# A change to a kernel

A Trainium2 kernel in raw Bass. Each change is traced through the code before it is run; then its result is given, and at the end why.

## The inputs

From the reference program:

~~~python
D_MODEL = 1024
BATCH = 1
SEQ = 2048
DEPTH = 1
GRID_W = 64
FNET_GROUPS = 4
FNET_GROUP_DIM = 128
FNET_WIDTH = FNET_GROUPS * FNET_GROUP_DIM
NA_HEADS = 8
NA_HEAD_DIM = 64
NA_WIDTH = NA_HEADS * NA_HEAD_DIM
NA_ROW_WIN = 8
NA_COL_WIN = 16
RPB_ROWS = 2 * NA_ROW_WIN - 1
RPB_COLS = 2 * NA_COL_WIN - 1
N_BRANCHES = 2
IN_WIDTH = FNET_WIDTH + 3 * NA_WIDTH + N_BRANCHES * D_MODEL
D_FF = 2816
CONV_W = 3
RMS_EPS = 1e-6
kernel_name = "fnet_natten_gated_hybrid_encoder"
_drawn_inputs = setup_inputs
def setup_inputs(seed: int = 0) -> dict:
    key = jax.random.key(seed)
    ks = jax.random.split(key, 16)
    f32 = jnp.float32
    L, D = DEPTH, D_MODEL
    nrm = lambda k, shape, scale: jax.random.normal(k, shape, f32) * scale
    return {
        "x": jax.random.normal(ks[0], (BATCH, SEQ, D), f32),
        "norm1_g": 1.0 + nrm(ks[1], (L, D), 0.05),
        "w_in": nrm(ks[2], (L, D, IN_WIDTH), D ** -0.5),
        "b_gate": nrm(ks[3], (L, N_BRANCHES, D), 0.1),
        "rpb": nrm(ks[4], (L, NA_HEADS, RPB_ROWS, RPB_COLS), 0.5),
        "w_fa": nrm(ks[5], (L, FNET_WIDTH, D), FNET_WIDTH ** -0.5),
        "w_nb": nrm(ks[6], (L, NA_WIDTH, D), NA_WIDTH ** -0.5),
        "w_out": nrm(ks[7], (L, D, D), D ** -0.5),
        "norm2_g": 1.0 + nrm(ks[8], (L, D), 0.05),
        "w_up": nrm(ks[9], (L, D, 2 * D_FF), D ** -0.5),
        "conv_w": nrm(ks[10], (L, CONV_W, 2 * D_FF), CONV_W ** -0.5),
        "conv_b": nrm(ks[11], (L, 2 * D_FF), 0.02),
        "w_down": nrm(ks[12], (L, D_FF, D), D_FF ** -0.5),
        "final_g": 1.0 + nrm(ks[13], (D,), 0.05),
    }
def setup_inputs(seed=0):
    import zlib
    import numpy as np
    out = dict(_drawn_inputs(seed))
    spreads = {}
    factors = {'b_gate': 3.641, 'conv_b': 4.155}
    for name, (base, spread) in spreads.items():
        noise = np.random.default_rng([zlib.crc32(name.encode()), seed]).standard_normal(out[name].shape)
        drawn = base * np.exp(spread * noise) if base else spread * noise
        out[name] = __import__('jax').numpy.asarray(drawn.astype(out[name].dtype))
    for name, factor in factors.items():
        out[name] = (out[name] * factor).astype(out[name].dtype)
    return out
~~~

## The kernel

This version passes the check below. Parts that the changes do not touch are left out, as marked.

~~~python
from contextlib import ExitStack
import numpy as np
import concourse.bass as bass
from concourse import mybir
F32 = mybir.dt.float32
F32R = mybir.dt.float32r
BF16 = mybir.dt.bfloat16
ALU = mybir.AluOpType
ACT = mybir.ActivationFunctionType
AX = mybir.AxisListType
P = 128
D = 1024
SEQ = 2048
KD = D // P
NTOK = SEQ // P
BLK = 512
# ... lines 17 to 20 left out
FNET_W = FNET_GROUPS * FNET_DIM
HEADS, HEAD_DIM = 8, 64
NA_W = HEADS * HEAD_DIM
# ... lines 24 to 26 left out
BANKS = 8
QR, QC = 8, 16
def f32(ap):
    return ap.bitcast(F32)
SPLIT = ((0, 0), (0, 1), (1, 0))
def at_least(engine, sem, value):
    if value > 0:
        engine.wait_ge(sem, value)
class Pool:
    def __init__(self, nc, ctx, tag):
        self.nc, self.ctx, self.tag = nc, ctx, tag
    def sb(self, name, shape, dt=F32):
        return self.ctx.enter_context(self.nc.sbuf_tensor(f"{self.tag}_{name}", shape, dt))
    def banks(self):
        return self.ctx.enter_context(self.nc.psum_tensor(f"{self.tag}_psum", [P, BANKS, BLK], F32))
    def sem(self, name):
        return self.ctx.enter_context(self.nc.semaphore(f"{self.tag}_{name}"))
    def sems(self, name, n):
        return [self.sem(f"{name}{i}") for i in range(n)]
# ... lines 46 to 54 left out
KR, KC = 16, 32
TI, TJ = ROWS // QR, GRID_W // QC
# ... lines 57 to 70 left out
AT_STORES = HEADS // 2 - 1 + TI
# ... lines 72 to 78 left out
def input_phase(nc, const_in, step, steps, low, raw, x, w_in, norm_g, b_gate, eye, rpb, mask, u_out, qT_out, v_out, kT_out, gT_out, gate_w,
                padded, shifted, tables, stored, padded_in):
    RAW, STAGES, XS = 2, 4, 2
    with ExitStack() as ctx:
# ... lines 83 to 86 left out
        wraw = raw[:, 0:RAW * D].rearrange("p (i k q) -> p i k q", i=RAW, k=KD)
        stage = raw[:, RAW * D:RAW * D + STAGES * BLK].rearrange("p (i t) -> p i t", i=STAGES)
        xt = m.sb("xt", [P, XS, D])
# ... lines 90 to 100 left out
        x_in = m.sems("x_in", XS)
# ... lines 102 to 108 left out
        w_in_raw = m.sems("w_in_raw", RAW)
        w_head = m.sem("w_head")
        w_tail = m.sem("w_tail")
        mm_done = m.sem("mm_done")
        evac_done = m.sem("evac_done")
        gate_stored = m.sem("gate_stored")
# ... lines 115 to 138 left out
        def _(sp):
            def load_w(t):
                if t >= RAW:
                    sp.wait_ge(w_tail, t - RAW + 1)
                sp.dma_start(wraw[:, t % RAW], w_in[src_tile[t]]).then_inc(w_in_raw[t % RAW], 16)
# ... lines 144 to 188 left out
            def load_gate(t):
                sp.wait_ge(w_tail, UQVK + t - RAW + 1)
                sp.dma_start(wraw[:, t % RAW], w_in[UQVK + t]).then_inc(w_in_raw[t % RAW], 16)
            def store_gate_w(t):
                sp.wait_ge(w_tail, UQVK + t + 1)
                at_least(sp, gate_stored, 16 * t)
                sp.dma_start(gate_w[t], f32(w[:, :, slot[UQVK + t] - KEPT])).then_inc(gate_stored, 16)
# ... lines 196 to 199 left out
            def table(n):
                j, r, to, at, rows = TABLES[n]
                src = shifted[j].rearrange("h q r c -> h q (r c)")[:, :, at * KC:(at + rows) * KC]
                dst = tables[j, :, r].rearrange("h q r c -> h q (r c)")[:, :, to * KC:(to + rows) * KC]
                sp.dma_start(dst, src).then_inc(padded_in, 16)
# ... lines 205 to 243 left out
            sp.wait_ge(gate_stored, 16 * NS)
            assert n == STORES
        @block.gpsimd
        def _(pool):
            for t in range(UQVK + NG):
                pool.wait_ge(w_head, t + 1)
                nc.gpsimd.tensor_tensor(half(1, t), wraw[:, t % RAW], f32(half(0, t)), ALU.subtract).then_inc(w_tail, 1)
        @block.vector
        def _(dve):
# ... lines 253 to 256 left out
            def head(t):
                dve.wait_ge(w_in_raw[t % RAW], 16 * (t // RAW + 1))
                if free_at[t]:
                    dve.wait_ge(mm_done, free_at[t])
                if UQVK + 2 <= t < UQVK + NS:
                    dve.wait_ge(gate_stored, 16 * (t - UQVK - 1))
                nc.vector.tensor_copy(half(0, t), wraw[:, t % RAW]).then_inc(w_head, 1)
            dve.wait_ge(const_in, 48)
# ... lines 265 to 306 left out
        def _(act):
            act.wait_ge(const_in, 48)
            def evac(n, func, **kw):
                act.wait_ge(mm_done, n + 1)
                if n >= STAGES:
                    act.wait_ge(stored[n % STAGES], 16 * (n // STAGES))
                nc.scalar.activation(stage[:, n % STAGES], ps[:, bank(n)], func, **kw).then_inc(evac_done, 1)
            def stats(t):
                act.wait_ge(x_in[t % XS], 16 * (t // XS + 1))
# ... lines 316 to 321 left out
            def h_heads(t):
                act.wait_ge(x_turned, t + 1)
                for g in range(2):
                    nc.scalar.activation(rows(0, slice(4 * g, 4 * g + 4), t),
                                         ps[:, 2 * (t % 2) + g].rearrange("p (k q) -> p k q", q=P),
                                         ACT.Copy).then_inc(head_done, 1)
# ... lines 328 to 339 left out
            for _ in range(16):
                act.wait_ge(mm_done, n + 1)
                act.wait_ge(stored[n % STAGES], 16 * (n // STAGES))
                nc.scalar.activation(stage[:, n % STAGES].rearrange("p (j b c) -> p j b c", b=QR, c=QC),
                                     ps[:, n % BANKS].rearrange("p (b j c) -> p j b c", b=QR, c=QC)[:, :, ::-1],
                                     ACT.Copy, scale=HEAD_DIM ** -0.5).then_inc(evac_done, 1)
# ... lines 346 to 354 left out
        def _(pe):
            pe.wait_ge(const_in, 48)
# ... lines 357 to 383 left out
            for t in range(NTOK):
# ... lines 385 to 387 left out
                if t == 0:
                    pe.wait_ge(w_tail, 4)
                slab(t, t)
            n = NTOK
            def narrow(t, n):
                pe.wait_ge(w_tail, t + 1)
# ... lines 394 to 398 left out
            pe.wait_ge(w_tail, 12)
# ... lines 400 to 405 left out
            for t in range(NG):
                pe.wait_ge(w_tail, UQVK + t + 1)
# ... lines 408 to 410 left out
def fourier_phase(nc, step, steps, low, raw, qk_in, qT, kT, u, pos_table, chan_table, fnT_out, gate_w, b_gate, gT_out,
                  in_stored, padded_in, stored, gate_stored):
    A = SEQ // P
    CW = 128
# ... lines 415 to 425 left out
    with ExitStack() as ctx:
# ... lines 427 to 430 left out
        st = m.sb("st", [P, A, CW])
# ... lines 432 to 436 left out
        Y = m.sb("Y", [P, 2, A, CW], F32R)
# ... lines 438 to 442 left out
        X = m.sb("X", [P, 2, 2 * XB, 2, P], F32R)
# ... lines 444 to 448 left out
        tab_in, u_in = m.sem("tab_in"), m.sems("u_in", URING)
# ... lines 450 to 453 left out
        gw_in, gate_mm, gate_out = m.sems("gw_in", KEPT), m.sem("gate_mm"), m.sem("gate_out")
# ... lines 455 to 461 left out
        def _(sp):
# ... lines 463 to 465 left out
            def load_u(h):
                if h >= URING:
                    sp.wait_ge(stored, 16 * (h - URING + 1))
                sp.dma_start(ub[:, h % URING], u[h]).then_inc(u_in[h % URING], 16)
            def store_group(g):
                sp.wait_ge(mirror_done, 3 * (g + 1))
                sp.dma_start(fnT_out[g * P:(g + 1) * P, :], flat(g)).then_inc(stored, 16)
# ... lines 473 to 492 left out
            for half in range(2):
                for dst, src in ((qraw, qT), (kraw, kT)):
                    sp.dma_start(dst[half * HEAD_DIM:(half + 1) * HEAD_DIM].rearrange("p r c -> p (r c)"),
                                 src[0:HEAD_DIM, :]).then_inc(qk_in, 16)
# ... lines 497 to 512 left out
        def _(dve):
            V = nc.vector
# ... lines 515 to 524 left out
            def dft16(h):
# ... lines 526 to 550 left out
                V.engine_nop().then_inc(y_ready, 1)
# ... lines 552 to 569 left out
                V.engine_nop().then_inc(y_ready, 1)
# ... lines 571 to 597 left out
        def _(act):
            def tables():
                act.wait_ge(tab_in, 32)
                nc.scalar.activation(ctab[:, 0], craw[:, :], ACT.Copy).then_inc(tab_head, 1)
                nc.scalar.activation(tab[:, 0], traw[:, :], ACT.Copy).then_inc(tab_head, 1)
            def heads(h):
                for e in range(2):
# ... lines 605 to 607 left out
                    nc.scalar.activation(Y[:, 0, e::2], ub[:, h % URING, e::2], ACT.Copy).then_inc(y_head, 1)
            def spectrum(g):
                for j in range(XB):
# ... lines 611 to 614 left out
                    nc.scalar.activation(X[:, 0, 2 * j:2 * j + 2].rearrange("p d r c -> p (d r c)")[:, 0:w],
                                         ps[:, (USES * g + j) % FB, 0:w], ACT.Copy).then_inc(x_head, 1)
            def reals(g):
                for q, (d, w) in enumerate(DS):
# ... lines 619 to 622 left out
                    nc.scalar.activation(real[:, n % 2, 0:w * P], ps[:, (USES * g + XB + 2 * q) % FB, 0:w * P],
                                         ACT.Copy, scale=ORTHO).then_inc(real_done, 1)
            def gates(*units):
                for v in units:
# ... lines 627 to 632 left out
                    act.dma_start(gT_out[t * P:(t + 1) * P, SEQ - BLK:SEQ], sig[:, v % 2]).then_inc(gate_stored, 16)
# ... lines 634 to 660 left out
        def _(pe):
# ... lines 662 to 669 left out
            def gates(*units):
                for v in units:
                    at_least(pe, gw_in[v % KEPT], 16 * (v // KEPT))
                    at_least(pe, gate_out, v - 1)
# ... lines 674 to 719 left out
def fourier_tables():
    A, N = SEQ // P, SEQ
# ... lines 722 to 725 left out
        pos[:, d] = np.concatenate([np.cos(th), -np.sin(th)], 1)
        if 0 < d < 8:
            sign = 1.0 if d == 6 else -1.0
            pos[:, 8 + d] = sign * np.concatenate([np.sin(th), np.cos(th)], 1)
    th = 2 * np.pi * ((b * c) % FNET_DIM) / FNET_DIM
    chan = np.stack([np.cos(th), np.sin(th)], 1)
# ... lines 732 to 739 stand in the diff
    N = HEADS * TILES
    PARTS = 4
    SB, PTB, OB, TB = (0, 1, 2), (3, 4), (5, 6), 7
    with ExitStack() as ctx:
        m = Pool(nc, ctx, "at")
        qraw, kraw = raw_queries(raw)
        size = 2 * SEQ
# ... lines 747 to 760 left out
        v_in, bias_in = m.sems("v_in", 2), [m.sems(f"bias_in{i}_", KINDS) for i in range(2)]
        k_in = m.sem("k_in")
        qk_heads, q_tail, k_tail = (m.sem(x) for x in ("qk_heads", "q_tail", "k_tail"))
# ... lines 764 to 766 left out
        def whole(h):
            return h + 2
# ... lines 769 to 771 left out
        def turn_at(n):
# ... lines 773 to 775 left out
            if pair == HEADS // 2 - 1 and t in (21, 25, 29):
                return pair, (t - 21) // 4
            return None
        block = ctx.enter_context(nc.Block())
        @block.sync
        def _(sp):
            sp.dma_start(ident[:, :], eye).then_inc(const_in, 16)
# ... lines 783 to 790 left out
            def load_raw(h, dst, src, tail, landed):
                sp.wait_ge(tail, whole(h - 1))
                for half in range(2):
                    sp.dma_start(dst[half * HEAD_DIM:(half + 1) * HEAD_DIM].rearrange("p r c -> p (r c)"),
                                 src[h * HEAD_DIM:(h + 1) * HEAD_DIM, :]).then_inc(landed, 16)
            def load(h):
                if h:
                    load_raw(h, qraw, qT, q_tail, qk_in)
                    load_raw(h, kraw, kT, k_tail, k_in)
# ... lines 800 to 805 left out
                load_values(h)
            def store(pair):
                sp.wait_ge(evac, 4 * (pair + 1))
                sp.dma_start(atT_out[pair * P:(pair + 1) * P, :], atT[:, :]).then_inc(stored, 16)
            for h in range(HEADS):
# ... lines 811 to 816 stand in the diff
                sp.wait_ge(evac, 4 * pair + i + 1)
                tokens = slice(i * QR * GRID_W, (i + 1) * QR * GRID_W)
                sp.dma_start(atT_out[pair * P:(pair + 1) * P, tokens],
                             atT[:, i * QR:(i + 1) * QR].rearrange("p r c -> p (r c)")).then_inc(stored, 16)
        @block.gpsimd
        def _(pool):
            G = nc.gpsimd
            up = slice(HEAD_DIM, P)
            for rows, heads in ((slice(0, QR), 3), (slice(QR, ROWS), 2 * PARTS)):
                pool.wait_ge(qk_heads, heads)
                if heads > 3:
                    pool.wait_ge(q_tail, 1)
                G.tensor_tensor(qs[up, 0, rows], qraw[up, rows], f32(qs[up, 0, rows]), ALU.subtract).then_inc(q_tail, 1)
            pool.wait_ge(q_tail, whole(0))
            for h in range(1, HEADS):
                s = h % 2
                pool.wait_ge(qk_heads, 2 * PARTS * h + PARTS)
                if h > 1:
                    pool.wait_ge(k_tail, whole(h - 1))
                G.tensor_tensor(qs[up, s], qraw[up], f32(qs[up, s]), ALU.subtract).then_inc(q_tail, 1)
                pool.wait_ge(qk_heads, 2 * PARTS * (h + 1))
                pool.wait_ge(q_tail, whole(h))
                G.tensor_tensor(kl[:, s], kraw[:, :], f32(kh[:, s]), ALU.subtract).then_inc(k_tail, 1)
        @block.vector
        def _(dve):
            V = nc.vector
# ... lines 843 to 849 left out
            def reduce(n):
# ... lines 851 to 856 left out
                V.tensor_tensor_reduce(out=halves[0], in0=halves[1],
                                       in1=bias_rows(bias[:, h % 2, KIND[j]], KIND[i]), scale=-1.0, scalar=3.0e38,
                                       op0=ALU.add, op1=ALU.min, accum_out=negmax[:, n:n + 1]).then_inc(s_red, 1)
            def copy(n):
# ... lines 861 to 863 left out
                V.tensor_copy(pT[:, n % 3], ps[:, PTB[n % 2]].rearrange("p (k q) -> p k q", k=KT)).then_inc(pT_copied, 1)
            def invert(n):
                dve.wait_ge(p_exp, n + 1)
                V.reciprocal(inverse[:, n:n + 1], total[:, n:n + 1]).then_inc(inverted, 1)
            def first_k_tail(rows, heads):
                dve.wait_ge(qk_heads, heads)
                V.tensor_tensor(kl[:, 0, rows], kraw[:, rows], f32(kh[:, 0, rows]), ALU.subtract).then_inc(k_tail, 1)
# ... lines 871 to 879 left out
        def _(act):
            def qk_head(h, part):
# ... lines 882 to 892 left out
                src = (qraw, kraw)[part // PARTS]
                nc.scalar.activation(dst[:, s, r], src[:, r], ACT.Copy).then_inc(qk_heads, 1)
# ... lines 895 to 900 left out
            def divide(n):
                h, t, _, _ = where(n)
                if n == 0:
                    act.wait_ge(fn_stored, 16 * FNET_GROUPS)
                    act.wait_ge(gate_stored, 16 * 2 * KD)
# ... lines 906 to 913 left out
            def turn(pair, i):
                act.wait_ge(turned, 4 * pair + i + 1)
                if pair and i == 0:
                    act.wait_ge(stored, 16 * pair)
                nc.scalar.activation(
                    atT[:, i * QR:(i + 1) * QR].rearrange("p b (j c) -> p j b c", c=QC),
                    ps[:, TB].rearrange("p (j b c) -> p j b c", b=QR, c=QC)[:, :, ::-1], ACT.Copy).then_inc(evac, 1)
            for part in (PARTS, PARTS + 1, 0, PARTS + 2, PARTS + 3, 1, 2, 3):
                qk_head(0, part)
            for n in range(-4, N + 1):
# ... lines 924 to 928 left out
                if 0 <= n < N:
# ... lines 930 to 932 left out
                    if h + 1 < HEADS and late <= t < late + 2 * PARTS:
                        qk_head(h + 1, t - late)
            turn(HEADS // 2 - 1, TI - 1)
        @block.tensor
        def _(pe):
            def scores(n):
                h, t, i, j = where(n)
                if n == 0:
                    pe.wait_ge(q_tail, 1)
                    pe.wait_ge(k_tail, 1)
                elif t == 0 or n == TJ:
                    pe.wait_ge(q_tail, whole(h))
                    pe.wait_ge(k_tail, whole(h))
# ... lines 946 to 980 left out
            pe.wait_ge(const_in, 48 + 16)
# ... lines 982 to 985 left out
                    transpose(n + 2)
                if n >= 0:
                    values(n)
                    if turn_at(n - 1):
                        turn(*turn_at(n - 1))
# ... lines 991 to 1010 stand in the diff
        turned_sb = m.sb("turned", [P, 1, KD, P])
        square = m.sb("square", [P, D], BF16)
        ident = m.sb("ident", [P, P])
        gain = m.sb("gain", [P, KD])
# ... lines 1015 to 1022 stand in the diff
        out_mm, x2_done, sumsq_done, mean_done, root_done, h2_done = (
            m.sem(s) for s in ("out_mm", "x2_done", "sumsq_done", "mean_done", "root_done", "h2_done"))
        turned, evac = m.sem("turned_mm"), m.sem("evac")
        order, mix_at, out_at = [("mix", 0)], [0], []
        for b in range(NBLK):
            for s in range(KD):
                if s < KD - 1 or b < NBLK - 1:
                    mix_at.append(len(order))
                    order.append(("mix", (s + 1) % KD))
                if b == 0:
                    out_at.append(len(order))
                    order.append(("out", s))
        FIRST = mix_at[KD] + KD % 2 + 1
        def raw_w(n):
# ... lines 1037 to 1042 stand in the diff
            return sum(w_slot(q) == w_slot(n) for q in range(n + 1))
        def loads(b, s):
            return (s < KD - 1 or b < NBLK - 1) + (b == 0)
        block = ctx.enter_context(nc.Block())
        @block.sync
# ... lines 1048 to 1054 stand in the diff
                at_least(sp, w_tail, n - 3 if n < FIRST else n - 1)
                kind, t = order[n]
# ... lines 1057 to 1068 stand in the diff
                sp.wait_ge(mix_tail, NBLK * KD)
                sp.wait_ge(hT_stored, 16 * (NTOK // 2))
# ... lines 1071 to 1082 stand in the diff
                    n = b * KD + s
                    at_least(sp, mix_done, n - 1)
                    for branch in range(2):
                        r = branch * D + s * P
                        sp.dma_start(gate[:, n % 2, branch], gT[r:r + P, b * BLK:(b + 1) * BLK]
                                     ).then_inc(g_in[n % 2], 16)
                    for _ in range(loads(b, s)):
                        if count[0] < len(order):
                            load_w()
                for t in range(TPB):
                    n = b * TPB + t
# ... lines 1094 to 1099 stand in the diff
                        load_a(b + 1, 2 * t + 1)
                    elif t == 1:
# ... lines 1102 to 1108 stand in the diff
                    count[0] += 1
                    kind, t = order[n]
                    pool.wait_ge(w_head, n + 1)
                    dst = w[:, :, t % 2] if kind == "mix" else wo[:, :, :, t]
                    nc.gpsimd.tensor_tensor(dst[:, 1], raw_w(n), f32(dst[:, 0]), ALU.subtract).then_inc(w_tail, 1)
# ... lines 1114 to 1124 stand in the diff
                if b < NBLK - 1:
                    for k in range(KA):
                        a_tails(b + 1, k)
        @block.vector
        def _(dve):
            V = nc.vector
            count = [0]
# ... lines 1132 to 1135 left out
            def w_heads(b, s, number):
                for _ in range(number):
                    n = count[0]
                    count[0] += 1
                    kind, t = order[n]
                    dve.wait_ge(w_in_raw[w_slot(n)], 16 * w_turn(n))
                    if kind == "mix":
                        at_least(dve, branch_mm, 2 * (b * KD + s))
                        dst = w[:, 0, t % 2]
                    else:
                        if t == 0:
                            dve.wait_ge(at_stored, 16 * AT_STORES)
                        dst = wo[:, 0, :, t]
                    V.tensor_copy(dst, raw_w(n)).then_inc(w_head, 1)
            def a_heads(b, k):
# ... lines 1151 to 1157 stand in the diff
                at_least(dve, mix_done, n)
                for branch in range(2):
                    dve.wait_ge(branch_mm, 2 * n + branch + 1)
                    V.tensor_tensor(prod[:, branch], ps[:, 2 * (n % 2) + branch], gate[:, n % 2, branch],
                                    ALU.mult).then_inc(multiplied, 1)
                dve.wait_ge(multiplied, 2 * n + 2)
                at_least(dve, mix_tail, n - 1)
                V.tensor_tensor(mix[:, n % 2], prod[:, 0], prod[:, 1], ALU.add).then_inc(mix_done, 1)
            def mix_tails(n):
                dve.wait_ge(mix_head, n + 1)
                V.tensor_tensor(mixed[:, 1, n % KD], mix[:, n % 2], f32(mixed[:, 0, n % KD]),
                                ALU.subtract).then_inc(mix_tail, 1)
            def finish(b, t):
                n = b * TPB + t
                c = slice(n, n + 1)
                dve.wait_ge(x_in[n % 3], 16 * (n // 3 + 1))
                for half in range(2):
                    dve.wait_ge(out_mm, 2 * n + half + 1)
                    part = xt[:, n % 3, half * HALF:(half + 1) * HALF]
                    V.tensor_tensor(part, ps[:, 4 + half], part, ALU.add).then_inc(x2_done, 1)
                dve.wait_ge(sumsq_done, n + 1)
                V.tensor_scalar(mean[:, c], sumsq[:, c], 1.0 / D, EPS, ALU.mult, ALU.add).then_inc(mean_done, 1)
                dve.wait_ge(root_done, n + 1)
                after(V.reciprocal(rstd[:, c], root[:, c]))
                after(V.tensor_scalar(corr[:, c], rstd[:, c], rstd[:, c], mean[:, c], ALU.mult, ALU.mult))
                after(V.tensor_scalar(scale[:, c], corr[:, c], -0.5, 1.5, ALU.mult, ALU.add))
                after(V.tensor_tensor(rstd[:, c], rstd[:, c], scale[:, c], ALU.mult))
# ... lines 1185 to 1195 stand in the diff
                mix_tails(b * KD + KD - 1)
                for t in range(TPB):
                    finish(b, t)
                    if b < NBLK - 1:
                        a_heads(b + 1, 2 * t)
# ... lines 1201 to 1207 stand in the diff
                    act.wait_ge(out_mm, 2 * TPB * (n // KD))
                nc.scalar.activation(mixed[:, 0, n % KD], mix[:, n % 2], ACT.Copy).then_inc(mix_head, 1)
            def stats(n):
                act.wait_ge(x2_done, 2 * n + 2)
                at_least(act, sumsq_done, n)
                nc.scalar.activation(square[:, :], xt[:, n % 3], ACT.Square,
                                     accum_out=sumsq[:, n:n + 1]).then_inc(sumsq_done, 1)
                act.dma_start(x2_out[n * P:(n + 1) * P, :], xt[:, n % 3]).then_inc(x2_stored[n % 3], 16)
                act.wait_ge(mean_done, n + 1)
                nc.scalar.activation(root[:, n:n + 1], mean[:, n:n + 1], ACT.Sqrt).then_inc(root_done, 1)
            def spill(n):
                act.wait_ge(turned, n + 1)
                if n:
                    act.wait_ge(hT_stored, 16 * n)
                for k in range(KD):
                    nc.scalar.activation(turned_sb[:, 0, k], ps[:, 6 + k // 4, (k % 4) * P:(k % 4 + 1) * P], ACT.Copy,
                                         scale=gain[:, k:k + 1]).then_inc(evac, 1)
# ... lines 1225 to 1230 stand in the diff
                    if b and s == 1:
                        spill(b * TPB - 1)
                for t in range(TPB):
                    stats(b * TPB + t)
                    if t:
                        spill(b * TPB + t - 1)
            spill(NTOK - 1)
        @block.tensor
        def _(pe):
            def branches(b, s):
                n = b * KD + s
                pe.wait_ge(w_tail, mix_at[n] + 1)
                for branch in range(2):
                    at_least(pe, multiplied, 2 * (n - 2) + branch + 1)
                    ks = range(branch * KA // 2, (branch + 1) * KA // 2)
                    for k in ks:
                        if s == 0:
                            pe.wait_ge(a_tail, b * KA + k + 1)
                        for a, c in SPLIT:
                            last = nc.tensor.matmul(ps[:, 2 * (n % 2) + branch], w[:, a, s % 2, k], act_s[:, c, k],
# ... lines 1251 to 1253 left out
            def output(b, t):
                n = b * TPB + t
                for half in range(2):
                    at_least(pe, x2_done, 2 * (n - 1) + half + 1)
                    if n == 0:
                        pe.wait_ge(w_tail, out_at[(half + 1) * SPH - 1] + 1)
# ... lines 1260 to 1268 left out
            def turn(n):
                pe.wait_ge(h2_done, n + 1)
                at_least(pe, evac, KD * n)
# ... lines 1272 to 1275 left out
            pe.wait_ge(const_in, 64 + 32)
# ... lines 1277 to 1286 left out
def conv_ffn_phase(nc, const_in, step, steps, x2, hT, w_up, w_down, conv, final_g, hid_d, split_d, out,
                   front, x2_stored, hT_stored, raw_in):
    FK = D_FF // P
    UP = 2 * FK
    PAIRS = FK // 2
    PASSES = 2
    HT = SEQ // PASSES
    KH = KD // 2
    PASS = FK * PASSES
    PER = 7
    UPI = PER * PASS
    MADE = PER * FK
    RING = 4
    HALF = D // 2
    TH = NTOK // 2
    SA, RA, RB = 6, 4, 4
    LAST = PASS - 1
    VAL, GATE = 0, 1
    PREP = 28
    with ExitStack() as ctx:
        m = Pool(nc, ctx, "ff")
        w = m.sb("w", [P, RING, 2, BLK], F32R)
# ... lines 1309 to 1317 stand in the diff
            u = Pool(nc, up, "ff")
            fs = u.sb("fs", [P, KH, BLK])
            with ExitStack() as first:
                wraw = Pool(nc, first, "ff").sb("wraw", [P, 2, PER, BLK])
            again = u.sb("again", [P, PER, 2, BLK], F32R)
# ... lines 1323 to 1336 left out
        w_raw, summed, w_head, w_tail, used = (
            m.sems("w_raw", 2), m.sem("summed"), m.sem("w_head"), m.sem("w_tail"), m.sem("used"))
        split_stored, again_in = m.sems("split_stored", RING), m.sems("again_in", PER)
# ... lines 1340 to 1342 left out
        hid_stored, fix_stored = m.sems("hid_stored", 2), m.sem("fix_stored")
        a_head, a_tail, step_used, bank_done, evicted = (
            m.sem(s) for s in ("a_head", "a_tail", "step_used", "bank_done", "evicted"))
        y_in = m.sem("y_in")
        sumsq_done, mean_done, root_done, y_done, stored = (
            m.sem(s) for s in ("sumsq_done", "mean_done", "root_done", "y_done", "stored"))
# ... lines 1349 to 1358 left out
        X, Y, V, Z, P2, P4, P3 = range(7)
# ... lines 1360 to 1369 left out
        def raws(p, k):
            if p == 0 and k >= 2:
                return early[:, 4 * (k - 2):4 * (k - 2) + 4]
            return st[:, 4 * (k % 2):4 * (k % 2) + 4]
        def raw_d(p, k):
            return st[:, k] if p else early_d[:, k]
        def source(p, i):
# ... lines 1377 to 1384 left out
            return st[:, 4 + k] if p else raws(0, k)[:, 2]
# ... lines 1386 to 1405 left out
        a_in, a_base = raw_in, (48 * PASSES,) * RA
# ... lines 1407 to 1413 left out
        def wait_a(engine, q):
            engine.wait_ge(a_in[q % RA], loaded(q, 0, a_base))
# ... lines 1416 to 1440 left out
        def _(sp):
            def load_pair(n):
                j = n % FK
                if n >= 2:
                    sp.wait_ge(w_tail, PER * (n - 1))
                for kh in range(2):
                    src = w_up[2 * j:2 * j + 2, :, kh * BLK:(kh + 1) * BLK].rearrange("r p c -> p r c")
                    sp.dma_start(wraw[:, n % 2, 4 * kh:4 * kh + 2], src).then_inc(w_raw[n % 2], 16)
            def load_a(p, k):
# ... lines 1450 to 1454 left out
                for s, (kh, blk) in enumerate(((0, 0), (0, 1), (1, 1))):
                    r, t = (KH * kh + k) * P, p * HT + blk * BLK
                    sp.dma_start(dst[:, s], hT[r:r + P, t:t + BLK]).then_inc(raw_in[k], 16)
# ... lines 1458 to 1464 left out
            def store_split(i):
                sp.wait_ge(w_tail, i + 1)
                sp.dma_start(split_d[i], f32(w[:, i % RING])).then_inc(split_stored[i % RING], 16)
            def load_split(i):
# ... lines 1469 to 1471 left out
                else:
                    sp.wait_ge(w_tail, MADE if s >= 3 else MADE - PER)
# ... lines 1474 to 1479 left out
            def load_raw(q):
                p, k = divmod(q, KD2)
                if q >= RA:
                    sp.wait_ge(a_tail, q - RA + 1)
                    sp.wait_ge(w_tail, MADE + q - RB + 1)
# ... lines 1485 to 1493 left out
                for n, (th, kh) in enumerate(pieces(q, 0)):
                    r = (KD2 * kh + k) * P
                    sp.dma_start(a_raw(q)[:, n], hid_d[r:r + P, th * HT:(th + 1) * HT]).then_inc(a_in[q % RA], 16)
                for n, (kh, ch) in enumerate(pieces(q, 1)):
                    r = KD2 * kh + k
                    src = w_down[ch * PAIRS + r // 2][:, r % 2 * HALF:(r % 2 + 1) * HALF]
                    sp.dma_start(b_raw(q)[:, n], src).then_inc(b_in[q % RB], 16)
# ... lines 1501 to 1516 left out
            def store_y(n):
                sp.wait_ge(y_done, n + 1)
                sp.dma_start(out[n * P:(n + 1) * P, :], y[:, n]).then_inc(stored, 16)
# ... lines 1520 to 1522 left out
            sp.dma_start(param[:, 0:UP], conv).then_inc(const_in, 16)
# ... lines 1524 to 1563 left out
            for q in range(2, NQ):
                load_raw(q)
                if q == 4:
                    sp.wait_ge(used, UPI)
                    every = bass.AP(final_g.tensor, final_g.offset, [[0, P], [1, D]])
                    sp.dma_start(gain[:, :], every).then_inc(const_in, 16)
# ... lines 1570 to 1583 left out
            sp.wait_ge(stored, 16 * NTOK)
# ... lines 1585 to 1589 left out
        def split_out(i, part):
            whole = w[:, i % RING, part]
# ... lines 1592 to 1595 left out
        def _(pool):
            def w_tails(i):
                pool.wait_ge(w_head, i + 1)
                nc.gpsimd.tensor_tensor(split_out(i, 1), parts(i), f32(split_out(i, 0)), ALU.subtract).then_inc(w_tail, 1)
# ... lines 1600 to 1605 left out
            pool.wait_ge(w_tail, PER)
# ... lines 1607 to 1612 left out
            for q in range(NQ):
                i = MADE + q
                pool.wait_ge(w_head, i + 1)
                nc.gpsimd.tensor_tensor(w[:, i % RING, 1], b_raw(q)[:, 0], f32(w[:, i % RING, 0]),
                                        ALU.subtract).then_inc(w_tail, 1)
        @block.vector
        def _(dve):
# ... lines 1620 to 1624 left out
            def sums(n):
                raw = wraw[:, n % 2]
# ... lines 1627 to 1633 left out
                T.tensor_tensor(raw[:, 6], raw[:, 4], raw[:, 3], ALU.subtract).then_inc(summed, 1)
            def combine(p, k):
                a, b, d, e = (raws(p, k)[:, s] for s in range(4))
                dve.wait_ge(raw_in[k], 48 * (p + 1))
# ... lines 1638 to 1659 left out
            def u_three(n):
                dve.wait_ge(p_mm, 3 * n + 3)
                dve.wait_ge(u_done, 7 * n + 1)
                T.tensor_tensor(c[:, n % 2, GATE, 0:BLK], c[:, n % 2, VAL, BLK:], bank(n, V), ALU.add).then_inc(u_done, 1)
# ... lines 1664 to 1697 left out
            def first_w_tail(i):
                dve.wait_ge(w_head, i + 1)
                T.tensor_tensor(split_out(i, 1), parts(i), f32(split_out(i, 0)), ALU.subtract).then_inc(w_tail, 1)
            def product(n):
                dve.wait_ge(silu_done, n + 1)
                dve.wait_ge(conv_done, 2 * n + 2)
                T.tensor_tensor(c[:, n % 2, VAL], val, gate, ALU.mult).then_inc(prod_done, 1)
# ... lines 1705 to 1712 left out
            def hid_tail(q):
                dve.wait_ge(a_head, q + 1)
                T.tensor_tensor(hid[:, q % SA, 1], a_raw(q)[:, 0], f32(hid[:, q % SA, 0]),
                                ALU.subtract).then_inc(a_tail, 1)
# ... lines 1717 to 1738 left out
            def normalise(n):
                s = slice(n, n + 1)
                if n == 0:
                    dve.wait_ge(const_in, 96 + 32)
# ... lines 1743 to 1762 left out
            dve.wait_ge(const_in, 96 + 16)
# ... lines 1764 to 1837 left out
        def _(act):
            def w_heads(i):
                act.wait_ge(summed, i // PER + 1)
                at_least(act, used, i - RING + 1)
                if i >= RING:
                    act.wait_ge(split_stored[i % RING], 16 * (i // RING))
                nc.scalar.activation(split_out(i, 0), parts(i), ACT.Copy).then_inc(w_head, 1)
            def hid_head(q):
# ... lines 1846 to 1853 left out
                nc.scalar.activation(hid[:, q % SA, 0], a_raw(q)[:, 0], ACT.Copy).then_inc(a_head, 1)
            def down_head(q):
# ... lines 1856 to 1865 left out
                nc.scalar.activation(w[:, i % RING, 0], b_raw(q)[:, 0], ACT.Copy).then_inc(w_head, 1)
# ... lines 1867 to 1871 left out
            def heads(p, first, last):
                for i in range(first, last):
# ... lines 1874 to 1884 left out
                    nc.scalar.activation(place(i)[:, 0], source(p, i), ACT.Copy).then_inc(c_head, 1)
            def first_product(n):
# ... lines 1887 to 1889 left out
                nc.scalar.activation(c[:, n % 2, VAL, 0:BLK], bank(n, X), ACT.Copy).then_inc(first_in, 1)
# ... lines 1891 to 1896 left out
            def silu(n):
                act.wait_ge(conv_done, 2 * n + 1)
                nc.scalar.activation(gate, gate, ACT.Silu).then_inc(silu_done, 1)
# ... lines 1900 to 1906 left out
            for k in range(KH):
                w_heads(k)
                if k == 2:
                    for s in range(3):
                        act.wait_ge(x2_stored[s], 16 * len(range(s, NTOK, 3)))
                    act.wait_ge(hT_stored, 16 * NTOK)
                heads(0, 4 * k, 4 * k + 4)
            act.wait_ge(const_in, 96 + 16)
# ... lines 1915 to 1957 left out
        def _(pe):
# ... lines 1959 to 1965 left out
            def four(n, k):
# ... lines 1967 to 1970 left out
                else:
                    pe.wait_ge(w_tail, i + 1)
# ... lines 1973 to 1985 left out
            def second(n, s):
# ... lines 1987 to 1990 left out
                else:
                    pe.wait_ge(w_tail, i + 1)
# ... lines 1993 to 2008 left out
            def down(p):
# ... lines 2010 to 2014 left out
                for ks in groups:
                    pe.wait_ge(a_tail, p * KD2 + ks[-1] + 1)
                    pe.wait_ge(w_tail, MADE + p * KD2 + ks[-1] + 1)
# ... lines 2018 to 2038 left out
def encoder_layer(nc, x, w_in, norm1_g, b_gate, rpb, w_mix, w_out, norm2_g, w_up, w_down, conv, final_g,
# ... lines 2040 to 2042 left out
    u, v = scratch("u", FNET_GROUPS, P, NTOK, FNET_DIM), scratch("v", HEADS, 4 * GRID_W, ROWS // 4, HEAD_DIM)
    qT, kT = scratch("qT", NA_W, SEQ), scratch("kT", NA_W, SEQ)
    gT = scratch("gT", 2 * D, SEQ)
    fnT, atT = scratch("fnT", FNET_W, SEQ), scratch("atT", NA_W, SEQ)
    x2, hT = scratch("x2", SEQ, D), scratch("hT", D, SEQ)
    padded = scratch("padded", 2, HEADS, REL_R, REL_C)
    shifted = scratch("shifted", KINDS, HEADS, QC, REL_R, KC)
    tables = scratch("tables", KINDS, HEADS, QR, QC, TAB_R, KC)
    hidden = scratch("hidden", D_FF, SEQ)
    split = scratch("split", 7 * (D_FF // P), P, 2, BLK)
    gate_w = scratch("gate_w", 2 * KD, P, 2, KD, P)
    with ExitStack() as outer:
        const_in = Pool(nc, outer, "in").sem("const_in")
        step, steps = Pool(nc, outer, "in").sem("step"), [0]
        qk_in = Pool(nc, outer, "at").sem("qk_in")
# ... lines 2058 to 2077 stand in the diff
    return w.reshape(KD, P, -1, P).transpose(2, 1, 0, 3)
def kernel(x, norm1_g, w_in, b_gate, rpb, w_fa, w_nb, w_out, norm2_g, w_up, conv_w, conv_b, w_down, final_g):
    import concourse.bacc as _bacc
    from concourse.bass_utils import run_bass_kernel_spmd as _run
    x, norm1_g, w_in, b_gate, rpb, w_fa, w_nb, w_out, norm2_g, w_up, conv_w, conv_b, w_down, final_g = (
        np.asarray(a) for a in (x, norm1_g, w_in, b_gate, rpb, w_fa, w_nb, w_out, norm2_g, w_up, conv_w, conv_b,
# ... lines 2084 to 2086 left out
    layout = {
        "x": x.reshape(SEQ, D),
        "w_in": column_tiles(w_in[0]),
# ... lines 2090 to 2092 left out
        "w_mix": column_tiles(np.concatenate([w_fa[0], w_nb[0]], axis=0)),
# ... lines 2094 to 2109 left out
    args.append(nc.dram_tensor("out_0_dram", (SEQ, D), F32, kind="ExternalOutput").ap())
# ... lines 2111 to 2113 left out
~~~

## The check

Each version is built for the chip and then run in the instruction-level simulator with its race detector on. The run must end, and the outputs must be finite and agree with the reference within bounds. A version can fail by a data race, a semaphore race, a deadlock, NaN or inf, wrong values, a read of memory that it has not written, or a refusal by the build. The simulator fills memory that was never written with NaN and refuses most reads of bytes that still belong to an earlier tile.

## Change 1, to the kernel above

~~~diff
--- before.py
+++ after.py
@@ -732,8 +732,11 @@
     return pos.astype(np.float32), chan.astype(np.float32)
 def window_mask():
     return np.full((P, 2 * HEADS * REL_R * REL_C // P), NEG, np.float32)
+def mixer_raws(raw):
+    return (raw[:, 0:4 * BLK].rearrange("p (i q) -> p i q", i=4),
+            raw[:, 4 * BLK:8 * BLK].rearrange("p (i k q) -> p i k q", i=2, k=KD))
 def attention_phase(nc, const_in, low, raw, qk_in, qT, kT, v, tables, eye, atT_out,
-                    fn_stored, gate_stored, stored):
+                    fn_stored, gate_stored, stored, fnT, w_mix, mo_w_in, mo_a_in):
     KT = KR * KC // P
     VG = ROWS // 4
     TILES = TI * TJ
@@ -811,6 +814,13 @@
                 load(h)
                 if h >= 4 and h % 2 == 0:
                     store((h - 4) // 2)
+            sp.wait_ge(q_tail, whole(HEADS - 1))
+            sp.wait_ge(k_tail, whole(HEADS - 1))
+            araw, wraw = mixer_raws(raw)
+            sp.dma_start(wraw[:, 0], w_mix[0]).then_inc(mo_w_in[0], 16)
+            for k in range(4):
+                sp.dma_start(araw[:, k], fnT[k * P:(k + 1) * P, 0:BLK]).then_inc(mo_a_in[k], 16)
+            sp.dma_start(wraw[:, 1], w_mix[1]).then_inc(mo_w_in[1], 16)
             pair = HEADS // 2 - 1
             store(pair - 1)
             for i in range(TI):
@@ -991,20 +1001,19 @@
             turn(HEADS // 2 - 1, TI - 1)
 def mixer_output_phase(nc, const_in, step, steps, x, fnT, atT, gT, w_mix, w_out, norm_g, eye, x2_out, hT_out,
                        front, x2_stored, hT_stored, raw_in,
-                       at_stored):
+                       at_stored, w_in_raw, a_in):
     KA = (FNET_W + NA_W) // P
     HALF = D // 2
     SPH = HALF // P
     with ExitStack() as ctx:
         m = Pool(nc, ctx, "mo")
-        araw = front[:, 0:4 * BLK].rearrange("p (i q) -> p i q", i=4)
-        wraw = front[:, 4 * BLK:8 * BLK].rearrange("p (i k q) -> p i k q", i=2, k=KD)
-        gate = front[:, 8 * BLK:12 * BLK].rearrange("p (i b q) -> p i b q", i=2, b=2)
-        prod = front[:, 12 * BLK:14 * BLK].rearrange("p (i q) -> p i q", i=2)
-        mix = front[:, 14 * BLK:16 * BLK].rearrange("p (i q) -> p i q", i=2)
+        araw, wraw = mixer_raws(front[0])
+        gate = front[1][:, 0:4 * BLK].rearrange("p (i b q) -> p i b q", i=2, b=2)
+        prod = front[1][:, 4 * BLK:6 * BLK].rearrange("p (i q) -> p i q", i=2)
+        mix = front[1][:, 6 * BLK:8 * BLK].rearrange("p (i q) -> p i q", i=2)
         act_s = m.sb("act", [P, 2, KA, BLK], F32R)
+        w = m.sb("w", [P, 2, 2, KA, P], F32R)
         mixed = m.sb("mixed", [P, 2, KD, BLK], F32R)
-        w = m.sb("w", [P, 2, 2, KA, P], F32R)
         wo = m.sb("wo", [P, 2, KD, KD, P], F32R)
         xt = m.sb("xt", [P, 3, D])
         h2 = m.sb("h2", [P, 2, D])
@@ -1015,8 +1024,7 @@
         sumsq, mean, root, rstd, corr, scale = (
             m.sb(s, [P, NTOK]) for s in ("sumsq", "mean", "root", "rstd", "corr", "scale"))
         ps = m.banks()
-        a_in, w_in_raw, g_in, x_in = (
-            m.sems("a_in", 4), m.sems("w_in", 4), m.sems("g_in", 2), m.sems("x_in", 3))
+        g_in, x_in = m.sems("g_in", 2), m.sems("x_in", 3)
         a_head, a_tail, w_head, w_tail = (m.sem(s) for s in ("a_head", "a_tail", "w_head", "w_tail"))
         branch_mm, multiplied, mix_done, mix_head, mix_tail = (
             m.sem(s) for s in ("branch_mm", "multiplied", "mix_done", "mix_head", "mix_tail"))
@@ -1037,6 +1045,10 @@
             if n < FIRST and n % 4 >= 2:
                 return h2[:, n % 2].rearrange("p (k q) -> p k q", q=P)
             return wraw[:, n % 2]
+        def raw_a(n):
+            if 4 <= n < KA:
+                return xt[:, (n - 4) // 2, n % 2 * BLK:(n % 2 + 1) * BLK]
+            return araw[:, n % 4]
         def w_slot(n):
             return n % 4 if n < FIRST else n % 2
         def w_turn(n):
@@ -1048,7 +1060,7 @@
         def _(sp):
             sp.dma_start(ident[:, :], eye).then_inc(const_in, 16)
             sp.dma_start(gain[:, :], norm_g).then_inc(const_in, 16)
-            count = [0]
+            count = [2]
             def load_w():
                 n = count[0]
                 count[0] += 1
@@ -1057,12 +1069,11 @@
                 sp.dma_start(raw_w(n), (w_mix if kind == "mix" else w_out)[t]).then_inc(w_in_raw[w_slot(n)], 16)
             def load_a(b, k):
                 n = b * KA + k
-                at_least(sp, a_tail, n - 3)
-                if n == KA // 2:
-                    sp.wait_ge(at_stored, 16 * AT_STORES)
+                if n >= KA:
+                    sp.wait_ge(a_tail, n - 3)
                 src = fnT if k < KA // 2 else atT
                 r = (k % (KA // 2)) * P
-                sp.dma_start(araw[:, n % 4], src[r:r + P, b * BLK:(b + 1) * BLK]).then_inc(a_in[n % 4], 16)
+                sp.dma_start(raw_a(n), src[r:r + P, b * BLK:(b + 1) * BLK]).then_inc(a_in[n % 4], 16)
             def load_quadrants():
                 sp.wait_ge(a_tail, NBLK * KA)
                 sp.wait_ge(w_tail, len(order))
@@ -1071,12 +1082,12 @@
                 for k in range(KD // 2):
                     for i, (half, blk) in enumerate(((0, 0), (0, 1), (1, 1))):
                         r = (KD // 2 * half + k) * P
-                        sp.dma_start(front[:, (4 * k + i) * BLK:(4 * k + i + 1) * BLK],
+                        c = 4 * (k % 2) + i
+                        sp.dma_start(front[k // 2][:, c * BLK:(c + 1) * BLK],
                                      hT_out[r:r + P, blk * BLK:(blk + 1) * BLK]).then_inc(raw_in[k], 16)
-            load_w()
-            for k in range(KA):
+            sp.wait_ge(at_stored, 16 * AT_STORES)
+            for k in range(KA // 2, KA):
                 load_a(0, k)
-            load_w()
             load_w()
             for b in range(NBLK):
                 for s in range(KD):
@@ -1094,6 +1105,8 @@
                     at_least(sp, h2_done, n - 2)
                     if n >= 3:
                         sp.wait_ge(x2_stored[n % 3], 16 * (n // 3))
+                    else:
+                        sp.wait_ge(a_tail, KA)
                     sp.dma_start(xt[:, n % 3], x[n * P:(n + 1) * P, :]).then_inc(x_in[n % 3], 16)
                     if b < NBLK - 1:
                         load_a(b + 1, 2 * t)
@@ -1102,7 +1115,7 @@
                         load_quadrants()
         @block.gpsimd
         def _(pool):
-            count = [0]
+            count = [1]
             def w_tails(number):
                 for _ in range(number):
                     n = count[0]
@@ -1114,11 +1127,9 @@
             def a_tails(b, k):
                 n = b * KA + k
                 pool.wait_ge(a_head, n + 1)
-                nc.gpsimd.tensor_tensor(act_s[:, 1, k], araw[:, n % 4], f32(act_s[:, 0, k]),
+                nc.gpsimd.tensor_tensor(act_s[:, 1, k], raw_a(n), f32(act_s[:, 0, k]),
                                         ALU.subtract).then_inc(a_tail, 1)
-            w_tails(1)
-            for k in range(KA):
-                a_tails(0, k)
+            pool.wait_ge(w_tail, 1)
             for b in range(NBLK):
                 for s in range(KD):
                     w_tails(loads(b, s))
@@ -1151,7 +1162,10 @@
                 n = b * KA + k
                 dve.wait_ge(a_in[n % 4], 16 * (n // 4 + 1))
                 at_least(dve, branch_mm, 2 * KD * b)
-                V.tensor_copy(act_s[:, 0, k], araw[:, n % 4]).then_inc(a_head, 1)
+                V.tensor_copy(act_s[:, 0, k], raw_a(n)).then_inc(a_head, 1)
+            def first_a_tail(k):
+                dve.wait_ge(a_head, k + 1)
+                V.tensor_tensor(act_s[:, 1, k], raw_a(k), f32(act_s[:, 0, k]), ALU.subtract).then_inc(a_tail, 1)
             def gated(b, s):
                 n = b * KD + s
                 dve.wait_ge(g_in[n % 2], 32 * (n // 2 + 1))
@@ -1185,11 +1199,14 @@
                 at_least(dve, turned, n - 1)
                 V.tensor_scalar(h2[:, n % 2], xt[:, n % 3], rstd[:, c], None, ALU.mult).then_inc(h2_done, 1)
             w_heads(0, 0, 1)
+            count[0] += 1
+            dve.wait_ge(w_head, 1)
+            V.tensor_tensor(w[:, 1, 0], raw_w(0), f32(w[:, 0, 0]), ALU.subtract).then_inc(w_tail, 1)
             for k in range(KA):
-                a_heads(0, k)
+                first_a_tail(k)
             for b in range(NBLK):
                 for s in range(KD):
-                    w_heads(b, s, loads(b, s))
+                    w_heads(b, s, loads(b, s) - (b == s == 0))
                     gated(b, s)
                     if s:
                         mix_tails(b * KD + s - 1)
@@ -1201,7 +1218,9 @@
                         a_heads(b + 1, 2 * t + 1)
         @block.scalar
         def _(act):
-            act.wait_ge(const_in, 64 + 32)
+            def first_a_head(k):
+                act.wait_ge(a_in[k % 4], 16 * (k // 4 + 1))
+                nc.scalar.activation(act_s[:, 0, k], raw_a(k), ACT.Copy).then_inc(a_head, 1)
             def mix_heads(n):
                 act.wait_ge(mix_done, n + 1)
                 if n >= KD:
@@ -1225,6 +1244,14 @@
                 act.wait_ge(evac, KD * (n + 1))
                 act.dma_start(hT_out.rearrange("(k p) t -> p k t", p=P)[:, :, n * P:(n + 1) * P],
                               turned_sb[:, 0]).then_inc(hT_stored, 16)
+            for k in range(KA // 2):
+                first_a_head(k)
+            act.wait_ge(w_in_raw[1], 16)
+            act.wait_ge(w_head, 1)
+            nc.scalar.activation(w[:, 0, 1], raw_w(1), ACT.Copy).then_inc(w_head, 1)
+            for k in range(KA // 2, KA):
+                first_a_head(k)
+            act.wait_ge(const_in, 64 + 32)
             for b in range(NBLK):
                 for s in range(KD):
                     mix_heads(b * KD + s)
@@ -1309,9 +1336,9 @@
         param = m.sb("param", [P, 64, 4])
         edge = m.sb("edge", [P, 4, 64])
         edge_p, edge_c, edge_n, fix = (edge[:, i, 0:n] for i, n in enumerate((UP, UP, UP, FK)))
-        st = front[:, 0:8 * BLK].rearrange("p (i q) -> p i q", i=8)
-        a_near = front[:, 0:8 * BLK].rearrange("p (i n t) -> p i n t", i=2, n=2)
-        c = front[:, 8 * BLK:16 * BLK].rearrange("p (s r t) -> p s r t", s=2, r=2)
+        st = front[0].rearrange("p (i q) -> p i q", i=8)
+        a_near = front[0].rearrange("p (i n t) -> p i n t", i=2, n=2)
+        c = front[1].rearrange("p (s r t) -> p s r t", s=2, r=2)
         vg = m.sb("vg", [P, 2, HT])
         val, gate = vg[:, 0], vg[:, 1]
         with ExitStack() as up:
@@ -2058,20 +2085,21 @@
         in_stored, padded_in = Pool(nc, outer, "in").sems("stored", 4), Pool(nc, outer, "in").sem("padded_in")
         fn_stored, gate_stored = Pool(nc, outer, "ft").sem("stored"), Pool(nc, outer, "ft").sem("gate_stored")
         at_stored = Pool(nc, outer, "at").sem("stored")
+        raw = Pool(nc, outer, "in").sb("raw", [P, 2 * SEQ])
+        mo_w_in, mo_a_in = Pool(nc, outer, "mo").sems("w_in", 4), Pool(nc, outer, "mo").sems("a_in", 4)
         with ExitStack() as ctx:
             low = Pool(nc, ctx, "in").sb("low", [P, LOW], F32R)
-            raw = Pool(nc, ctx, "in").sb("raw", [P, 2 * SEQ])
             input_phase(nc, const_in, step, steps, low, raw, x, w_in, norm1_g, b_gate, eye, rpb, mask, u, qT, v, kT, gT,
                         gate_w, padded, shifted, tables, in_stored, padded_in)
             fourier_phase(nc, step, steps, low, raw, qk_in, qT, kT, u, pos_table, chan_table, fnT, gate_w, b_gate, gT,
                           in_stored, padded_in, fn_stored, gate_stored)
             attention_phase(nc, const_in, low, raw, qk_in, qT, kT, v, tables, eye, atT,
-                            fn_stored, gate_stored, at_stored)
-        front = Pool(nc, outer, "mo").sb("front", [P, 16 * BLK])
+                            fn_stored, gate_stored, at_stored, fnT, w_mix, mo_w_in, mo_a_in)
+        front = (raw, Pool(nc, outer, "mo").sb("front", [P, 8 * BLK]))
         x2_stored, hT_stored = Pool(nc, outer, "mo").sems("x2_stored", 3), Pool(nc, outer, "mo").sem("hT_stored")
         raw_in = Pool(nc, outer, "ff").sems("raw_in", KD // 2)
         mixer_output_phase(nc, const_in, step, steps, x, fnT, atT, gT, w_mix, w_out, norm2_g, eye, x2, hT,
-                           front, x2_stored, hT_stored, raw_in, at_stored)
+                           front, x2_stored, hT_stored, raw_in, at_stored, mo_w_in, mo_a_in)
         conv_ffn_phase(nc, const_in, step, steps, x2, hT, w_up, w_down, conv, final_g, hidden, split, out,
                        front, x2_stored, hT_stored, raw_in)
 def column_tiles(w):
~~~

### Trace

1. The hunks, in order.
- `mixer_raws(raw)` gives `araw` (columns 0 to 4·BLK) and `wraw` (4·BLK to 8·BLK). `attention_phase` gains `fnT, w_mix, mo_w_in, mo_a_in`.
- SP in attention: after all `load(h)`, two waits, then six DMAs into `raw`.
- Mixer: `front` becomes a pair; `w` is allocated before `mixed`; `a_in`, `w_in_raw` come from outside.
- `raw_a(n)` puts chunks 4 to 7 in `xt`.
- SP in the mixer: `count = [2]`; `load_a` waits changed; quadrants split over `front[0]`, `front[1]`; the first loads changed; the `xt` load gains `wait_ge(a_tail, KA)`.
- Pool: `count = [1]`, first tails dropped, `wait_ge(w_tail, 1)`.
- DVE: `first_a_tail`, the tail of weight 0, one head fewer at (0,0).
- ACT: `first_a_head`, the head of weight 1, `const_in` wait moved later.
- FFN views; the outer function moves `raw` and two semaphore lists outward.

2. Space. `raw` is [P, 2·SEQ] = 4096 fp32 = 16 KiB, and `mixer_raws` needs 8·512 = 4096 columns, which fits exactly. The old `front` was 16·512·4 = 32 KiB; now 16 + 16. The mixer and FFN total is unchanged. In the earlier phases `raw` was live together with `low` before as well. `raw` merely comes below `low`, so those totals are unchanged too.

3. Does the prefetch overwrite `raw` while attention reads it? `raw` holds `qraw` and `kraw` through `raw_queries(raw)`. Their readers are the ACT `qk_head`s and the Pool and DVE tails. Per head, `q_tail` rises for `qs[up, s]` and `k_tail` for `kl[:, s]`. With `whole(h) = h + 2`, `q_tail` at head 0 gains 2 and one more per head: 2 + 7 = 9 = `whole(7)`. The last Pool q tail waits `qk_heads >= 2*PARTS*7 + PARTS`, so all q heads are done; the last k tail waits `2*PARTS*8`, so all heads are done. Both waits stand before the first prefetch. These same waits guard `load_raw`. This place closes.

4. Does the prefetched `fnT` have its bytes in DRAM? `fnT_out` is stored by SP in `store_group` on `fn_stored`. ACT waits `fn_stored >= 16*FNET_GROUPS` in `divide(0)`. SP has no printed wait at the prefetch itself, but it waits `q_tail >= whole(7)`. Pool's last tail needs `qk_heads` of head 7, which ACT issues in the loop where `t >= late` of head 6, after `divide(0)`. So the chain runs fn_stored → ACT → `qk_heads` → Pool → `q_tail` → SP. `w_mix` is an input. Ordered.

5. Who else touches `raw` until the mixer? Attention's remaining work goes nowhere through `raw` in printed lines. The values' loads use `load_values`, buffers left out; apart from the prefetch's `mixer_raws`, the phase names `raw` only for `raw_queries`.

6. Does a prefetch outlive the attention Block? The DMAs' semaphores are waited on in the mixer by ACT (`a_in`, `w_in_raw[1]`) and DVE (`w_in_raw[0]`), and they are now outer semaphores, so they are not released. The destination `raw` is outer too, so no other tensor takes its bytes.

7. `order` starts mix 0, mix 1, out 0, mix 2, out 1, … `w_slot(n) = n % 4` for n < FIRST. mix 0 uses slot 0, `wraw[:, 0]`, semaphore 0; mix 1 uses slot 1, semaphore 1. The prefetch increments match. `count = [2]` then loads n = 2 into `h2[:, 0]`. `at_least(sp, w_tail, n - 3)` gives −1, no wait. For n = 3, `h2[:, 1]`, also none; n = 4 goes to `wraw[:, 0]` after `w_tail >= 1`. Pace: before, SP loaded one and then two more before the loop, three in all; now 2 + 1 = 3. Same.

8. Chunk loads. `a_in` slot k for chunks 0 to 3 gets 16 in attention. Mixer chunks 4 to 7 increment `a_in[0..3]` to 32. Two in flight on one semaphore? Chunk 4's DMA may be issued while chunk 0's is incomplete. The Trainium skill says on DMA semaphores that two DMAs in flight sharing one semaphore let partial counts pass a wait. The old code waited `a_tail >= n - 3` there, which proved chunk n − 4 landed; the new code has only `at_stored`. Is there another order? SP issues chunk 4 after `wait_ge(at_stored, 16 * AT_STORES)`. `at_stored` is raised by stores SP issued after the prefetches, but the skill states that completion is not FIFO per issuing engine. So the stores' completion does not prove chunk 0's landing.

9. Does something else between prove it? The attention Block may end with a barrier among engines, but SP's stream does not wait for the prefetch's completion in any printed line. `step` and `steps` are not passed to attention. In the mixer ACT waits `a_in[0] >= 16`, but SP does not wait on ACT before `load_a(0, 4)`. `wait_ge(a_tail, …)` applies only for n >= KA. So ACT's `wait_ge(a_in[0], 16)` may be met with part of chunk 0's sixteen increments and part of chunk 4's. That is exactly a wait that different increments can meet.

10. Can timing hide it? Chunk 0's DMA is issued around head 7's start, long before the last `atT` store, so in time chunk 0 lands first. A detector that follows order rather than time would still see an unordered increment and wait. One check is whether SP's semaphore order could come through another engine: `at_stored` stores wait on `evac`, raised by ACT, which does not wait on `mo_a_in`. No path exists.

11. `w_in_raw[0]`, n = 4: SP waits `w_tail >= 1`, raised by DVE after its head waited `w_in_raw[0] >= 16`; ordered. `w_in_raw[1]`, n = 5: `w_tail >= 2`, Pool's tail of weight 1 after ACT's head on `w_head >= 2`; ordered. ACT waits `w_head >= 1` before raising it, and DVE's next head at `count` 2 follows `first_a_tail(7)`, which waits ACT's chunk 7 head, issued after ACT's weight head. So `w_head` is in order.

12. `xt` reuse: chunks 4 to 7 occupy `xt[:, 0:2]`; x loads for n < 3 wait `a_tail >= 8`. `w_tail` order: DVE raises 1, Pool waits 1. Pool's `a_tails` for b = 1 follow DVE's heads, which follow DVE's eight tails. `h2` raw use is as before. Moving ACT's `const_in` wait later touches no `gain` read before `spill`.

13. Quadrants: k = 0, 1 in `front[0]` at 4·(k % 2) + i; k = 2, 3 in `front[1]`. The old column (4k + i)·BLK maps there. FFN's `st` is `front[0]`, `raws(0, k >= 2)` reads `early`, left out, matching `c`'s former bytes.

14. Weighing: space, data order, weight counts and the `xt` hand-over close. What stays open is `a_in[k]`: chunk k + 4's increments are not ordered behind ACT's wait for chunk k. The structure holds on every schedule, since no wait stands between. The forecast is a semaphore race at `act.wait_ge(a_in[k % 4], 16 * (k // 4 + 1))`; the residual doubt is an end-of-block ordering that the printed lines do not show.

Verdict before the run: it fails with a semaphore race (chance of passing: 30 in 100).

### Result

The version passed the check. It also gave the right result on a Trainium2 chip.

## Why change 1 passed

A near version failed with a semaphore race:

~~~text
SemaphoreRace: Pool (I-10380) increments semaphore 195:mo_w_tail from 1 to 2 and is not ordered after PE (I-11741)'s wait for it >= 1, which can be met by DVE (I-10510) (incremented it to 1) and also by this update: on hardware the wait may pass after either.
~~~

From that version to this one:

~~~diff
--- before.py
+++ after.py
@@ -1130,4 +1130,5 @@
                 nc.gpsimd.tensor_tensor(act_s[:, 1, k], raw_a(n), f32(act_s[:, 0, k]),
                                         ALU.subtract).then_inc(a_tail, 1)
+            pool.wait_ge(w_tail, 1)
             for b in range(NBLK):
                 for s in range(KD):
~~~

The rule behind the message is that an increment which a wait does not count, but which can also meet it, must be ordered after that wait or after the increments that it counts. `w_tail` now has two raisers. DVE makes the tail of weight 0, `V.tensor_tensor(w[:, 1, 0], ...).then_inc(w_tail, 1)`; Pool starts at `count = [1]` with weight 1. PE's `branches(0, 0)` waits `w_tail >= mix_at[0] + 1`, which is 1.

Pool's first tail needs only `w_head >= 2`, raised by ACT's `activation(w[:, 0, 1], ...)`, and ACT's instruction waits only for `w_in_raw[1] >= 16` and `w_head >= 1`, neither of which waits for DVE's tail. So Pool could raise `w_tail` before DVE finishes. That matches the near version's message: Pool's update "from 1 to 2", PE's wait for >= 1, DVE or Pool able to meet it. Nothing printed orders the two raises, so PE's wait for 1 could pass on Pool's raise, before `w[:, 1, 0]` is written. The matmul itself still stands behind `pe.wait_ge(a_tail, b * KA + k + 1)`, which DVE raises in `first_a_tail` after that tail; the message reports the ambiguous wait and not a read of unwritten data. `pool.wait_ge(w_tail, 1)` makes DVE's raise come first.

The shared `a_in` also holds. Chunk 4 is loaded after `sp.wait_ge(at_stored, 16 * AT_STORES)`; AT_STORES is 3 + 4 = 7, and five of the seven stores are issued by SP after the prefetches. Prefetches and stores all span 128 partitions, so k is 16. By the DMA page, each engine's semaphore increment lands only after its earlier writes. The full count therefore shows chunk 0 landed. That the simulator reasons likewise is not printed.

The trace in hindsight. The forecast was wrong at steps 8 to 10. Step 8 took "completion is not FIFO per issuing engine" as covering these transfers and concluded that "the stores' completion does not prove chunk 0's landing"; step 10 added "No path exists". The number of DMA engines was not checked. The page's own example is a later k = 1 DMA after an earlier k = 16 one. Here `araw[:, k]` and `atT[:, i * QR:(i + 1) * QR]` both have 128 as the slowest dimension, giving k = 16, and the increment is a strongly ordered write on each engine. `store(pair - 1)` and the `TI` stores stand after the prefetches on SP, and `AT_STORES` counts every one. Those printed lines close the question for the chip.

Step 12 dealt with the riskiest place in half a sentence, "DVE raises 1, Pool waits 1". It did not ask what PE's wait for 1 could accept without that line, although steps 11 and 12 had the raisers in hand. Step 14 repeated the error of steps 8 to 10 with "no wait stands between", although `sp.wait_ge(at_stored, 16 * AT_STORES)` stands there, and it left `pool.wait_ge(w_tail, 1)` unnamed.

To carry over. When a change gives one counting semaphore a second raiser, check which increments can meet each wait. Before calling a shared DMA semaphore racy, compute k for the transfers and look for a later all-engine DMA from the same issuing engine whose full count was awaited.
